# A change to a kernel

A Trainium2 kernel in Tile for eight cores. Each change is traced through the code before it is run; then its result is given, and at the end why.

## The inputs

From the reference program:

~~~python
D_MODEL = 1024
BATCH = 1
SEQ = 256
DEPTH = 2
HEAD_DIM = 64
N_HEADS_A = 4
N_HEADS_B = 6
N_HEADS_C = 6
WIDTH_A = N_HEADS_A * HEAD_DIM
WIDTH_B = N_HEADS_B * HEAD_DIM
WIDTH_C = N_HEADS_C * HEAD_DIM
MIX_WIDTH = WIDTH_A + WIDTH_B + WIDTH_C
DIFF_DIM = HEAD_DIM // 2
ROPE_THETA = 500000.0
ROPE_FRACTION = 4
Q_BLOCK = 128
DILATED_CONFIGS = ((128, 1), (512, 4), (2048, 16))
SW_BLOCK = 64
GRID_W = 64
NA_ROWS_MAX = 8
NA_COLS = 16
D_FF_DENSE = 2816
N_EXPERTS = 8
TOP_K = 2
D_FF_EXPERT = 3584
N_DENSE = (DEPTH + 1) // 2
N_MOE = DEPTH // 2
DEEPNORM_ALPHA = (2 * DEPTH) ** 0.25
DEEPNORM_BETA = (8 * DEPTH) ** -0.25
LN_EPS = 1e-5
NEG = -1e30
kernel_name = 'hybrid_diff_dilated_natten_moe_encoder'
_drawn_inputs = setup_float32
def setup_float32(seed: int = 0) -> dict:
    key = jax.random.key(0)
    ks = jax.random.split(key, 18)
    D = D_MODEL
    f32 = jnp.float32
    def nrm(k, shape, scale):
        return jax.random.normal(k, shape, f32) * scale
    col_scale = np.ones(3 * MIX_WIDTH, np.float32)
    off = 0
    for w in (WIDTH_A, WIDTH_B, WIDTH_C):
        col_scale[off + 2 * w: off + 3 * w] = DEEPNORM_BETA
        off += 3 * w
    return {
        'x': nrm(ks[0], (BATCH, SEQ, D), 1.0),
        'w_in': nrm(ks[1], (DEPTH, D, 3 * MIX_WIDTH), D ** -0.5) * jnp.asarray(col_scale),
        'w_out': nrm(ks[2], (DEPTH, MIX_WIDTH, D), MIX_WIDTH ** -0.5 * DEEPNORM_BETA),
        'beta_mix': 1.0 + nrm(ks[3], (DEPTH, MIX_WIDTH), 0.02),
        'diff_lambda': nrm(ks[4], (DEPTH, 4, DIFF_DIM), 0.1),
        'diff_norm_g': 1.0 + nrm(ks[5], (DEPTH, HEAD_DIM), 0.02),
        'na_rpb': nrm(ks[6], (DEPTH, N_HEADS_C, 2 * NA_ROWS_MAX - 1, 2 * NA_COLS - 1), 0.02),
        'ln1_g': 1.0 + nrm(ks[7], (DEPTH, D), 0.02),
        'ln1_b': nrm(ks[8], (DEPTH, D), 0.02),
        'ln2_g': 1.0 + nrm(ks[9], (DEPTH, D), 0.02),
        'ln2_b': nrm(ks[10], (DEPTH, D), 0.02),
        'ffn_w_gate': nrm(ks[11], (N_DENSE, D, D_FF_DENSE), D ** -0.5),
        'ffn_w_up': nrm(ks[12], (N_DENSE, D, D_FF_DENSE), D ** -0.5),
        'ffn_w_down': nrm(ks[13], (N_DENSE, D_FF_DENSE, D), D_FF_DENSE ** -0.5 * DEEPNORM_BETA),
        'moe_w_router': nrm(ks[14], (N_MOE, D, N_EXPERTS), D ** -0.5),
        'moe_w_gate': nrm(ks[15], (N_MOE, N_EXPERTS, D, D_FF_EXPERT), D ** -0.5),
        'moe_w_up': nrm(ks[16], (N_MOE, N_EXPERTS, D, D_FF_EXPERT), D ** -0.5),
        'moe_w_down': nrm(ks[17], (N_MOE, N_EXPERTS, D_FF_EXPERT, D), D_FF_EXPERT ** -0.5 * DEEPNORM_BETA),
    }
def setup_float32(seed=0):
    import zlib
    import numpy as np
    out = dict(_drawn_inputs(seed))
    spreads = {}
    factors = {'beta_mix': 7.239, 'diff_lambda': 3.895, 'diff_norm_g': 8.0, 'na_rpb': 64.0}
    for name, (base, spread) in spreads.items():
        noise = np.random.default_rng([zlib.crc32(name.encode()), seed]).standard_normal(out[name].shape)
        drawn = base * np.exp(spread * noise) if base else spread * noise
        out[name] = __import__('jax').numpy.asarray(drawn.astype(out[name].dtype))
    for name, factor in factors.items():
        out[name] = (out[name] * factor).astype(out[name].dtype)
    return out
def setup_inputs():
    return {k: jnp.asarray(v).astype(jnp.bfloat16) for k, v in setup_float32(0).items()}
~~~

## The kernel

This version passes the check below. Parts that the changes do not touch are left out, as marked.

~~~python
import math
import numpy as np
import ml_dtypes
import concourse.bass as bass
from concourse import mybir
BF = mybir.dt.bfloat16
F32 = mybir.dt.float32
I32 = mybir.dt.int32
ALU = mybir.AluOpType
AF = mybir.ActivationFunctionType
AX = mybir.AxisListType
ALL = [list(range(8))]
NEG = -1e30
ALPHA = 4 ** 0.25
EPS = 1e-5
GUW = 10752
NMIN = 48
S8 = ("core_a", "core_b", "hbm")
def input_shard_spec():
    return {
        "w_out": (None, S8, None),
        "beta_mix": (None, S8),
        "ffn_w_gate": (None, None, S8),
        "ffn_w_up": (None, None, S8),
        "ffn_w_down": (None, S8, None),
        "moe_w_gate": (None, None, None, S8),
        "moe_w_up": (None, None, None, S8),
        "moe_w_down": (None, None, S8, None),
    }
def _bf(a):
    return np.ascontiguousarray(np.asarray(a, np.float32).astype(ml_dtypes.bfloat16))
def _kind(core):
    return "A" if core < 2 else ("B" if core < 5 else "C")
def _log_table():
    logs = np.log(np.array([1.0, 2.0, 3.0]))
    best = None
    for c in np.linspace(-2, 2, 8001):
        v = (logs + c).astype(np.float32)
        q = v.astype(ml_dtypes.bfloat16).astype(np.float32)
        d = q - v
        err = d.max() - d.min()
        if best is None or err < best[0]:
            best = (err, q)
    return best[1]
# ... lines 45 to 97 left out
    def bits(a):
        return np.ascontiguousarray(a.reshape(8, 128, -1).astype(np.float32)).view(np.uint16)
    tab = np.concatenate([_bf(perm).view(np.uint16), bits(rope), _bf(bias).reshape(8, 128, 512).view(np.uint16), bits(flags)], 2)
    return np.ascontiguousarray(tab).view(np.float32)
def kernel(tc, ins, outs):
    nc = tc.nc
    out = outs[0]
    V, A, G, T = nc.vector, nc.scalar, nc.gpsimd, nc.tensor
# ... lines 106 to 123 left out
    with contextlib.ExitStack() as es:
# ... lines 125 to 133 left out
        def after(dma, marker):
            if marker is not None:
                tc.add_manual_dep(dma.ins, marker.ins.name, mybir.DependencyInfo(
                    mybir.DependencyClass.Sync, mybir.DependencyReason.DATA), reason="prefetch")
        def order(ins, prev):
            tc.add_manual_dep(ins.ins, prev.ins.name, mybir.DependencyInfo(
                mybir.DependencyClass.NoSync, mybir.DependencyReason.SCHED_ONLY), reason="order")
        def bcast(outt, int_, **kw):
            with tc.collective(replica_groups=ALL, shared_outs=[outt], sems=1) as cc:
                (recv,) = cc.sems
                inc = cc.remote_dma_broadcast_einops(outt, int_, remote_sem=recv, **kw)
                cc.wait_inc(recv, inc, acquire=[outt])
        SPD = nc.sync.dma_start
        pid = nc.sync.partition_id()
        ge2 = (pid + 6) // 8
        ge5 = (pid + 3) // 8
        qoff = pid * 128 + ge2 * 512 + ge5 * 768
        st = ge2 * 128 + 256
        chead = (pid - 5) * ge5 * 2
        E = [mg.tile([128, GUW], BF, name=f"E{i}", tag="mg") for i in range(2)]
        wins = [E[i][:, 0:3072].rearrange("p (j k f) -> p j k f", j=3, k=8) for i in range(2)]
        wgF = E[0][:, 3072:5888].rearrange("p (k f) -> p k f", k=8)
        wuF = E[0][:, 5888:8704].rearrange("p (k f) -> p k f", k=8)
        wdF = E[1][:, 3072:6144].rearrange("p (k f) -> p k f", k=3)
        wo = [E[0][:, 8704:9728], E[1][:, 6144:7168]]
        def load_win(l, j):
            return SPD(wins[l][:, j], ins["w_in"][l].rearrange("(k p) f -> p k f", p=128)[:, :, bass.ds(qoff + j * st, 128)])
        x = ins["x"]
        pidV = nc.vector.partition_id()
        AD = nc.scalar.dma_start
        tiny = cp.tile([128, 1], F32, name="tiny")
        V.memset(tiny[:], 0.0)
        def table(fn, marker=None):
            t_ = sm.tile([128, 1], F32, name="tt")
            a_ = A.activation(t_[:], tiny[:], fn)
            after(a_, marker)
            return a_
        tb0 = table(AF.Exp)
        cb = cp.tile([128, 320], BF, name="cb")
        ident, jrev = cb[:, 0:128], cb[:, 128:256]
        selt = cb[:, 256:320].rearrange("p (c m) -> p c m", c=2)
        xtok = sp.tile([128, 2, 1024], BF, name="xtok", tag="rcv")
        SPD(xtok[:, 0, :], x[0, 0:128, :])
        SPD(cb[:], d_cb[:, :])
        SPD(xtok[:, 1, :], x[0, 128:256, :])
        load_win(0, 1)
        load_win(0, 0)
        tabf = sp.tile([128, 848], F32, name="tab")
        d_tab2 = d_tab[bass.ds(pid, 1), :, :].rearrange("o p f -> (o p) f")
        SPD(tabf[:, 0:576], d_tab2[:, 0:576])
        tab = tabf[:].bitcast(BF)
        perm = tab[:, 0:128]
        rope = tabf[:, 64:576].rearrange("p (a f) -> p a f", a=2)
        cbias = tab[:, 1152:1664].rearrange("p (c k) -> p c k", c=2)
        flg = tabf[:, 832:848]
        rt = ins["na_rpb"]
        rpb = [sp.tile([128, 2, 2, 256], BF, name=f"rg{l}") for l in range(2)]
        pidA = nc.scalar.partition_id()
        cheadA = (pidA - 5) * ((pidA + 3) // 8) * 2
        def load_rpb(l, hs, dma=SPD, ch=chead, cs=(0, 1), bs=(0, 1)):
            for h in hs:
                for c in cs:
                    for b in bs:
                        src = bass.AP(rt[0].tensor, (ch + h) * 465 + l * 6 * 465 + (6 - 2 * c + b) * 31 - 48, [[1, 64], [31, 4], [1, 64]])
                        d_ = dma(rpb[l][64 * b:64 * b + 64, h, c, :].rearrange("p (r k) -> p r k", r=4), src)
                        if dma is AD:
                            after(d_, tb0)
            return d_
        load_rpb(0, (0,), AD, cheadA)
        SPD(tabf[:, 576:848], d_tab2[:, 576:848])
        load_win(0, 2)
        load_rpb(0, (1,))
        dl = cp.tile([128, 2, 128], BF, name="dl")
        AD(dl[:], ins["diff_lambda"].rearrange("l a d -> l (a d)").partition_broadcast(128))
        bet = cp.tile([128, 2], BF, name="bet")
        AD(bet[:], ins["beta_mix"].rearrange("l p -> p l"))
        gn = cp.tile([128, 2], BF, name="gn")
        for h in range(2):
            AD(gn[64 * h:64 * h + 64, :], ins["diff_norm_g"].rearrange("l p -> p l"))
        SPD(wo[0], ins["w_out"][0])
        SPD(wgF, ins["ffn_w_gate"][0].rearrange("(k p) f -> p k f", p=128))
        xres_b = sp.tile([128, 256], BF, name="xres_b")
        for q in range(4):
            SPD(xres_b[32 * q:32 * q + 32, :], x[0, bass.ds(pid * 32, 32), 256 * q:256 * q + 256])
        SPD(wuF, ins["ffn_w_up"][0].rearrange("(k p) f -> p k f", p=128))
        selqt = cp.tile([4, 128], BF, name="selqt")
        SPD(selqt[:], d_selq[:, :])
        lnp = sp.tile([4, 4, 2, 256], BF, name="lnp", tag="xa")
        for i, nm in enumerate(("ln1_g", "ln1_b", "ln2_g", "ln2_b")):
            SPD(lnp[:, i], ins[nm].rearrange("l (q f) -> q l f", q=4))
        cf = cp.tile([128, 776], F32, name="cf")
        SPD(cf[:], d_cf[:, :])
        identf, onesb, iota, onesf = cf[:, 0:128], cf[:, 128:256], cf[:, 256:768], cf[:, 768:776]
        SPD(wdF[:, 0:2, :], ins["ffn_w_down"][0, 0:256, :].rearrange("(k p) f -> p k f", p=128))
        SPD(wdF[0:96, 2, :], ins["ffn_w_down"][0, 256:352, :])
        pending = []
        def q_(cost, fn):
            pending.append((cost, fn))
        def issue(budget, marker):
            while pending and pending[0][0] <= budget:
                cost, fn = pending.pop(0)
                budget -= cost
                after(fn(), marker)
        def issue_upto(n, marker):
            while pending and not (len(wgus) == n and pending[0][0] == 1.39 and len(pending) % 6 == 0):
                cost, fn = pending.pop(0)
                after(fn(), marker)
        wr = cp.tile([128, 8, 8], BF, name="wr")
        mb = cp.tile([128, 512], BF, name="mb")
        g2b = cp.tile([128, 2, 128], BF, name="g2b")
        upper, ones_b = mb[:, 0:128], mb[:, 128:256]
        aI = mb[:, 256:512].rearrange("p (i m) -> p i m", i=2)
        wdp = mw.tile([128, 4, 1024], BF, name="wdp")
        wgus = []
        def ld_gu(e, nm, o, h):
            if o == 0 and h == 0:
                w = mg.tile([128, GUW], BF, name="wgu", tag="mg")
                wgus.append(w)
            ks = slice(4 * h, 4 * h + 4)
            wv = wgus[e][:, 0:7680].rearrange("p (k f) -> p k f", k=8)
            d_ = SPD(wv[:, ks, o:o + 448], ins[nm][0, e].rearrange("(k p) f -> p k f", p=128)[:, ks])
            if o and h:
                merges.append((e, lambda wv=wv: G.tensor_copy(wv[:, :, 448:512], wv[:, :, 896:960])))
            return d_
        def ld_dn(e, a, n):
            return SPD(wgus[e][:, 7680:10752].rearrange("p (k f) -> p k f", k=3)[:, a:a + n], ins["moe_w_down"][0, e, a * 128:(a + n) * 128, :].rearrange("(k p) f -> p k f", p=128))
        merges = []
        def merge_upto(e, marker):
            while merges and merges[0][0] <= e:
                m_i = merges.pop(0)[1]()
                after(m_i, marker)
                if "xg" in marks and e > 2:
                    order(m_i, marks["xg"])
        for j in (1, 0, 2):
            q_(1.46, lambda j=j: load_win(1, j))
        q_(0.8, lambda: SPD(wo[1], ins["w_out"][1]))
        for e in range(8):
            for nm, o in (("moe_w_gate", 0), ("moe_w_up", 512)):
                for h in range(2):
                    q_(1.39, lambda e=e, nm=nm, o=o, h=h: ld_gu(e, nm, o, h))
                    if e == 0 and o == 0:
                        for c in range(2):
                            for b in range(2):
                                q_(0.2, lambda h=h, c=c, b=b: load_rpb(1, (h,), cs=(c,), bs=(b,)))
            q_(0.8, lambda e=e: ld_dn(e, 2, 1))
            q_(1.6, lambda e=e: ld_dn(e, 0, 2))
            if e == 2:
                for t in range(2):
                    q_(1.6, lambda t=t: SPD(wdp[64 * t:64 * t + 64], ins["moe_w_down"][0].rearrange("(j two) r d -> two r j d", two=2)[t, 384:448]))
                q_(0.45, lambda: SPD(wr[:], ins["moe_w_router"][0].rearrange("(k p) e -> p k e", p=128)))
                q_(0.36, lambda: SPD(mb[:], d_mb[:, :]))
                for i_, nm in enumerate(("ln2_g", "ln2_b")):
                    q_(0.2, lambda i_=i_, nm=nm: SPD(g2b[:, i_, :], ins[nm][1:2, bass.ds(pid * 128, 128)].rearrange("o d -> (o d)").partition_broadcast(128)))
        zero = cp.tile([128, 128], BF, name="zero")
        zmov = cp.tile([128, 512], BF, name="zmov")
        V.memset(zero[:], 0.0)
        V.memset(zmov[:], 0.0)
        marks = {}
        def warm(n, marker):
            pool_, tg_ = (pm, "m") if marks.get("pb_closed") else (pb, "big")
            wt_ = pool_.tile([128, 512], F32, name="warm", tag=tg_)
            for _ in range(n):
                after(T.matmul(wt_[:], zero[:], zmov[:], start=True, stop=True), marker)
        issue(1.5, None)
        warm(6, None)
        xT = sp.tile([128, 8, 256], BF, name="xT", tag="xc")
        for half in range(2):
            tp = pm.tile([128, 4, 256], BF, name="tp0", tag="m")
            for c in range(2):
                for k in range(4):
                    T.transpose(tp[:, k, c * 128:(c + 1) * 128], xtok[:, c, (half * 4 + k) * 128:(half * 4 + k + 1) * 128], ident)
            mk = V.tensor_copy(xT[:, half * 4:half * 4 + 4, :], tp[:])
            warm(1 + 2 * half, mk)
        nlam, fvec, dfs = [], [], []
        def make_lam(l):
            li = 0.8 - 0.6 * math.exp(-0.3 * l)
            pr = sm.tile([128, 2, 32], F32, name="pr")
            d4 = dl[:, l, :].rearrange("p (a b d) -> p a b d", a=2, b=2)
            V.tensor_tensor(pr[:], d4[:, :, 0, :], d4[:, :, 1, :], op=ALU.mult)
            ss = sm.tile([128, 2], F32, name="ss")
            V.tensor_reduce(ss[:], pr[:], axis=AX.X, op=ALU.add)
            ee = sm.tile([128, 2], F32, name="ee")
            A.activation(ee[:], ss[:], AF.Exp)
            df = cp.tile([128, 1], F32, name=f"df{l}")
            V.scalar_tensor_tensor(df[:], ee[:, 1:2], -li, ee[:, 0:1], op0=ALU.add, op1=ALU.subtract)
            nl = cp.tile([128, 1], F32, name=f"nlam{l}")
            nlam.append(nl)
            dfs.append(df)
        def finish_lam(l, mk):
            li = 0.8 - 0.6 * math.exp(-0.3 * l)
            after(G.tensor_tensor(nlam[l][:], dfs[l][:], flg[:, 0:1], op=ALU.mult), mk)
            t0 = sm.tile([128, 1], F32, name="t0")
            after(G.tensor_scalar(t0[:], gn[:, l:l + 1], 1.0 - li, -1.0, op0=ALU.mult, op1=ALU.add), mk)
            G.tensor_scalar(t0[:], t0[:], flg[:, 0:1], 1.0, op0=ALU.mult, op1=ALU.add)
            fv = cp.tile([128, 1], F32, name=f"fv{l}")
            G.tensor_tensor(fv[:], t0[:], bet[:, l:l + 1], op=ALU.mult)
            fvec.append(fv)
        vx = [sp.tile([128, 2, 2, 65], BF, name=f"vx{i}") for i in range(1)]
        V.memset(vx[0][:, :, :, 64:65], 1.0)
        lnb = sp.tile([128, 4, 2, 256], BF, name="lnb")
        def make_lnb(mk):
            for i in range(4):
                ps = pb.tile([128, 512], F32, name="ps", tag="big")
                after(T.matmul(ps[:], selqt[:], lnp[:, i].rearrange("p a f -> p (a f)"), start=True, stop=True), mk)
                A.copy(lnb[:, i].rearrange("p a f -> p (a f)"), ps[:])
        mhalf = cp.tile([128, 1], F32, name="mhalf")
        V.memset(mhalf[:], -0.5)
        make_lam(0)
        make_lam(1)
        jrevC = sp.tile([128, 128], BF, name="jrevC")
        def attention(l, mov, stat):
            w = wins[l]
            w_out = wo[l]
            qkr = []
            qk = [pm.tile([128, 256], F32, name="qk%d" % i, tag="m") for i in (1, 0)]
            def project(i, ks):
                for k in ks:
                    mm_i = T.matmul(qk[1 - i][:], w[:, i, k, :], mov(k), start=(k == 0), stop=(k == 7))
                return mm_i
            def rotate(i):
                bf = sp.tile([128, 256], BF, name="qkb%d" % i, tag="qkb%d" % i)
                A.copy(bf[:], qk[1 - i][:])
                t1 = sp.tile([128, 256], F32, name="t1", tag="t1%d" % i)
                V.tensor_tensor(t1[:], qk[1 - i][:], rope[:, 0, :], op=ALU.mult)
                rp = pm.tile([128, 256], F32, name="rp", tag="m")
                T.matmul(rp[:], perm, bf[:], start=True, stop=True)
                t2 = sp.tile([128, 256], F32, name="t2", tag="t2%d" % i)
                V.tensor_tensor(t2[:], rp[:], rope[:, 1, :], op=ALU.mult)
                r = sp.tile([128, 256], BF, name="qkr%d" % i, tag="qkr%d" % i)
                (G if l == 0 and i else V).tensor_tensor(r[:], t1[:], t2[:], op=ALU.add)
                qkr.append(r)
                if l == 0 and i == 1:
                    A.activation(jrevC[:], jrev, AF.Copy, scale=flg[:, 2:3])
            first = project(1, range(1))
            project(1, range(1, 8))
            if l:
                project(0, range(5))
                rotate(1)
                project(0, range(5, 8))
            else:
                project(0, range(8))
                rotate(1)
            rotate(0)
            kr, qr = qkr
            def values():
                v_ps = pm.tile([128, 2, 128], F32, name="v_ps", tag="m")
                for c in range(2):
                    for k in range(8):
                        v_i = T.matmul(v_ps[:, c, :], stat(k, c), w[:, 2, k, :], start=(k == 0), stop=(k == 7))
                        if l == 0:
                            order(v_i, marks["s"])
                return v_ps
            if l:
                v_ps = values()
            v_sb = vx[0]
            qm = sp.tile([128, 2, 2, 256], BF, name="qm", tag="qm")
            for m in range(2):
                V.tensor_scalar(qm[:, 0, m, :], qr[:], flg[:, 3 + m:4 + m], None, op0=ALU.mult)
            for m in range(2):
                qm_i = A.activation(qm[:, 1, m, :], qr[:], AF.Copy, scale=flg[:, 5 + m:6 + m])
            if l:
                A.copy(v_sb[:, :, :, 0:64], v_ps[:].rearrange("p c (h d) -> p c h d", h=2))
            else:
                finish_lam(0, qm_i)
                finish_lam(1, qm_i)
            p_sb = [sp.tile([128, 2, 2, 256], BF, name="p_sb%d" % h, tag="p_sb%d" % h) for h in range(2)]
            nmx = [[sm.tile([128, 2], F32, name="nmx%d%d" % (h, m)) for m in range(2)] for h in range(2)]
            small = lambda nm: [sm.tile([128, 2], F32, name=nm + str(h)) for h in range(2)]
            s1, an, rs, s0c, ssq, bas, fac = (small(nm) for nm in ("s1", "an", "rs", "s0c", "ssq", "bas", "fac"))
            pT = sp.tile([128, 2, 2, 2, 256], BF, name="pT", tag="pT")
            osq = [sp.tile([128, 64], F32, name="osq%d" % c, tag="osq%d" % c) for c in range(2)]
            o0 = [sp.tile([128, 2, 64], F32, name="o0%d" % h, tag="t1%d" % h) for h in range(2)]
            ow = [sp.tile([128, 2, 64], F32, name="ow%d" % h, tag="t2%d" % h) for h in range(2)]
            on = sp.tile([128, 2, 2, 64], BF, name="on", tag="on")
            ms_ = tc.manual_schedule(engines={mybir.EngineType.DVE, mybir.EngineType.Activation})
            ms_.__enter__()
            pts = {}
            def score(h, m):
                s_ps = pb.tile([128, 2, 256], F32, name="s_ps", tag="big")
                for c in range(2):
                    T.matmul(s_ps[:, c, :], jrev, cbias[:, c, :], start=True, stop=False)
                    T.matmul(s_ps[:, c, :], jrevC[:], rpb[l][:, h, c, :], start=False, stop=False)
                    marks["s"] = T.matmul(s_ps[:, c, :], qm[:, h, m, c * 128:(c + 1) * 128], kr[:], start=False, stop=True)
                V.tensor_reduce(nmx[h][m][:], s_ps[:], axis=AX.X, op=ALU.max, negate=True)
                if l == 0 and (h, m) == (1, 1):
                    v_ps = values()
                    A.copy(v_sb[:, :, :, 0:64], v_ps[:].rearrange("p c (h d) -> p c h d", h=2))
                for c in range(2):
                    A.activation(p_sb[h][:, m, c, :], s_ps[:, c, :], AF.Exp, bias=nmx[h][m][:, c:c + 1])
            def flip(h, m):
                pts[h, m] = pm.tile([128, 2, 256], BF, name="pt_ps", tag="m")
                for c in range(2):
                    for kc in range(2):
                        T.transpose(pts[h, m][:, kc, c * 128:(c + 1) * 128], p_sb[h][:, m, c, kc * 128:(kc + 1) * 128], ident)
                (A.copy if h else V.tensor_copy)(pT[:, h, m], pts[h, m][:])
            o_l = {}
            def weigh(h, m):
                o_l[h, m] = pb.tile([128, 2, 65], F32, name="o_ps", tag="big")
                for c in range(2):
                    for kc in range(2):
                        mko = T.matmul(o_l[h, m][:, c, :], pT[:, h, m, kc, c * 128:(c + 1) * 128], v_sb[:, kc, h, :], start=(kc == 0), stop=(kc == 1))
                return mko
            def first_map(h):
                V.tensor_scalar(an[h][:], o_l[h, 0][:, :, 64], nlam[l][:], None, op0=ALU.mult)
                V.tensor_copy(s1[h][:], o_l[h, 0][:, :, 64])
                V.scalar_tensor_tensor(s0c[h][:], s1[h][:], flg[:, 1:2], s1[h][:], op0=ALU.mult, op1=ALU.mult)
                (A.copy if h else V.tensor_copy)(o0[h][:], o_l[h, 0][:, :, 0:64])
            def inv(h):
                V.reciprocal(rs[h][:], o_l[h, 1][:, :, 64])
            def amp(h):
                V.tensor_tensor(an[h][:], an[h][:], rs[h][:], op=ALU.mult)
            def mix(h):
                for c in range(2):
                    V.scalar_tensor_tensor(ow[h][:, c, :], o_l[h, 1][:, c, 0:64], an[h][:, c:c + 1], o0[h][:, c, :], op0=ALU.mult, op1=ALU.add)
            def square(h):
                for c in range(2):
                    V.scalar_tensor_tensor(osq[c][:], ow[h][:, c, :], 1.0, ow[h][:, c, :], op0=ALU.mult, op1=ALU.mult, accum_out=ssq[h][:, c:c + 1])
            def norm(h):
                V.scalar_tensor_tensor(bas[h][:], ssq[h][:], flg[:, 8:9], s0c[h][:], op0=ALU.mult, op1=ALU.add)
                if h == 0:
                    G.tensor_tensor(fac[h][:], bas[h][:], mhalf[:].to_broadcast([128, 2]), op=ALU.pow)
                else:
                    V.reciprocal(bas[h][:], bas[h][:])
                    table(AF.Sqrt)
                    A.activation(fac[h][:], bas[h][:], AF.Sqrt)
                    if l:
                        table(AF.Exp)
            def scale_o(h):
                V.tensor_tensor(on[:, :, h, :], ow[h][:], fac[h][:].rearrange("p (c o) -> p c o", o=1).to_broadcast([128, 2, 64]), op=ALU.mult)
# ... lines 463 to 497 left out
            ot_ps = pm.tile([128, 256], BF, name="ot_ps", tag="m")
            for c in range(2):
                T.transpose(ot_ps[:, c * 128:(c + 1) * 128], on[:, c].rearrange("p h d -> p (h d)"), ident)
            oT = sp.tile([128, 256], BF, name="oT", tag="oT")
            V.tensor_scalar(oT[:], ot_ps[:], fvec[l][:], None, op0=ALU.mult)
            ms_.__exit__(None, None, None)
            return first, lambda c, hf, ps: T.matmul(ps, oT[:, c::2], w_out[:, hf * 512:(hf + 1) * 512], start=True, stop=True)
        def rs_ln(proj, xres, gi, nm, npre, pool=None):
            src = sp.tile([128, 2, 1024], BF, name="src", tag="src")
            for hf in range(2):
                for c in range(2):
                    ps = pm.tile([128, 512], F32, name="part", tag="m")
                    pj_i = proj(c, hf, ps[:])
                    mk = (V.tensor_copy if c == 0 else A.copy)(src[:, c, hf * 512:(hf + 1) * 512], ps[:])
            issue(npre, mk)
            if nm != "b":
                warm(3, pj_i)
            if nm == "c":
                router_bias(mk)
            if nm == "b":
                warm(5, mk)
            if nm == "a":
                make_lnb(mk)
            rcv = sp.tile([128, 2, 1024], BF, name="rcv" + nm, tag="rcv")
            with tc.collective(replica_groups=ALL, shared_outs=[rcv[:]], sems=2) as cc:
                incs = [cc.remote_dma_broadcast_einops(rcv[:, :, 512 * i:512 * i + 512], src[:, :, 512 * i:512 * i + 512], remote_sem=cc.sems[i], rearrange="R (S t) c f -> S (R t) c f") for i in range(2)]
                for i in range(2):
                    cc.wait_inc(cc.sems[i], incs[i], acquire=[rcv[:, :, 512 * i:512 * i + 512]])
            stp = pm.tile([128, 2], F32, name="stp", tag="m")
            T.matmul(stp[:], onesb, flg[:, 11:13], start=True, stop=False)
            y = pm.tile([128, 256], F32, name="y", tag="m")
            for q in range(4):
                for c in range(2):
                    mky = T.matmul(y[32 * q:32 * q + 32, :], selt[:, c, :], rcv[:, c, 256 * q:256 * q + 256], start=(c == 0), stop=(c == 1))
            marks["src"] = mk
            warm(4 if nm == "b" else 3, mky)
            z = sp.tile([128, 256], F32, name="z", tag="z")
            st2 = sm.tile([128, 2], F32, name="st2")
            V.scalar_tensor_tensor(z[:], xres[:], ALPHA, y[:], op0=ALU.mult, op1=ALU.add, accum_out=st2[:, 0:1])
            junk = sp.tile([128, 256], F32, name="junk", tag="zg")
            A.activation(junk[:], z[:], AF.Square, accum_out=st2[:, 1:2])
            if nm == "c":
                raw_logits(z)
            T.matmul(stp[:], onesb, st2[:], start=False, stop=True)
            var = sm.tile([128, 1], F32, name="var")
            mean = sm.tile([128, 2], F32, name="mean")
            mk = V.tensor_copy(mean[:], stp[:])
            if nm != "c":
                warm(4 if nm == "a" else 5, mk)
            V.scalar_tensor_tensor(var[:], mean[:, 0:1], mean[:, 0:1], mean[:, 1:2], op0=ALU.mult, op1=ALU.subtract, reverse1=True)
            rstd = sm.tile([128, 1], F32, name="rstd" + nm)
            G.tensor_tensor(rstd[:], var[:], mhalf[:], op=ALU.pow)
            g_, b_ = lnb[:, 2 * (gi % 2), gi // 2, :], lnb[:, 2 * (gi % 2) + 1, gi // 2, :]
            zg = sp.tile([128, 256], F32, name="zg", tag="zg")
            V.scalar_tensor_tensor(zg[:], z[:], mean[:, 0:1], g_, op0=ALU.subtract, op1=ALU.mult)
            xb = (pool or sp).tile([128, 256], BF, name="xb", tag="xb")
            def make_xb(mk):
                after(V.scalar_tensor_tensor(xb[:], zg[:], rstd[:], b_, op0=ALU.mult, op1=ALU.add), mk)
            if nm == "c":
                return xb, mean, rstd, make_xb
            make_xb(None)
            def residual():
                xn = (pool or sp).tile([128, 256], F32, name="xn" + nm, tag="xn" + nm)
                V.scalar_tensor_tensor(xn[:], zg[:], rstd[:], b_, op0=ALU.mult, op1=ALU.add)
                return xn
            return xb, residual
        wrf = cp.tile([128, 8, 8], F32, name="wrf")
        iob = cp.tile([128, 256], BF, name="iob")
        lgb = cp.tile([32, 2, 8], F32, name="lgb")
        def router_bias(mk):
            after(G.tensor_copy(iob[:], iota[:, 0:256]), mk)
            tr = []
            for i in range(2):
                t_ps = pm.tile([128, 2, 128], BF, name="t_ps", tag="m")
                for j in range(2):
                    after(T.transpose(t_ps[:, j, :], lnb[:, i, 1, j * 128:(j + 1) * 128], ident), mk)
                t_ = sp.tile([128, 2, 128], BF, name="trp", tag=("xs", "junk2")[i])
                A.copy(t_[:], t_ps[:])
                tr.append(t_)
            gq = tr[0][:].rearrange("p j (q t) -> p q j t", q=4)[:, :, :, 0:8]
            V.tensor_tensor(wrf[:].rearrange("p (q j) e -> p q j e", j=2), wr[:].rearrange("p (q j) e -> p q j e", j=2), gq, op=ALU.mult)
            warm(3, mk)
            lb = pm.tile([32, 2, 8], F32, name="lb", tag="m")
            for i in range(2):
                for k in range(8):
                    q, j = k // 2, k % 2
                    T.matmul(lb[:, i, :], tr[i][:, j, 32 * q:32 * q + 32], wr[:, k, :], start=(k == 0), stop=(k == 7))
            A.copy(lgb[:], lb[:])
        lgp = []
        def raw_logits(z):
            tf_ps = pm.tile([128, 2, 128], F32, name="tf_ps", tag="m")
            for j in range(2):
                T.transpose(tf_ps[:, j, :], z[:, j * 128:(j + 1) * 128], identf)
            zT = mw.tile([128, 2, 128], F32, name="zT")
            marks["zT"] = V.tensor_copy(zT[:], tf_ps[:])
            lg = pm.tile([32, 8], F32, name="lg", tag="m")
            lgp.append((lg, zT))
        def gather_T(xb, nm, need_stat, npre):
            tp = pm.tile([128, 2, 128], BF, name="tp", tag="m")
            for j in range(2):
                T.transpose(tp[:, j, :], xb[:, j * 128:(j + 1) * 128], ident)
            xs = sp.tile([128, 256], BF, name="xs", tag="xs")
            mk = V.tensor_copy(xs[:].rearrange("p (q j t) -> p j q t", q=4, j=2), tp[:].rearrange("p j (q t) -> p j q t", q=4))
            issue(npre, mk)
            warm(4 if nm == "a" else 3, mk)
            xa = sp.tile([128, 8, 256], BF, name="xa" + nm, tag="xa")
            with tc.collective(replica_groups=ALL, shared_outs=[xa[:]], sems=2) as cc:
                incs = [cc.remote_dma_broadcast_einops(xa[:, :, 128 * i:128 * i + 128], xs[:, 128 * i:128 * i + 128], remote_sem=cc.sems[i], repeat="R p f -> S p R f") for i in range(2)]
                for i in range(2):
                    cc.wait_inc(cc.sems[i], incs[i], acquire=[xa[:, :, 128 * i:128 * i + 128]])
            mov = lambda k: xa[:, :, k * 32:(k + 1) * 32]
            if not need_stat:
                return mov, None
            xc = sp.tile([128, 8, 256], BF, name="xc" + nm, tag="xc")
            xav = xa[:].rearrange("p r (k t) -> p k r t", k=8)
            for i in range(4):
                (A.copy if i == 3 else V.tensor_copy)(xc[:, 2 * i:2 * i + 2, :].rearrange("p k (r t) -> p k r t", r=8), xav[:, 2 * i:2 * i + 2])
            stat = lambda k, c: xc[:, k, c * 128:(c + 1) * 128]
            return mov, stat
        _, proj = attention(0, lambda k: xT[:, k, :], lambda k, c: xT[:, k, c * 128:(c + 1) * 128])
        xres0 = sp.tile([128, 256], F32, name="xres0", tag="xres0")
        G.tensor_copy(xres0[:], xres_b[:])
        xb, res = rs_ln(proj, xres0, 0, "a", 5.3)
        mov, _ = gather_T(xb, "a", False, 7.0)
        xn = res()
        hF = sp.tile([128, 3, 256], BF, name="hF")
        hps = [pm.tile([128, 2, 256], F32, name="hp", tag="m") for _ in range(3)]
        hqs = [pb.tile([128, 2, 256], F32, name="hq", tag="big") for _ in range(3)]
        for half in range(2):
            for fc in range(3):
                n = 128 if fc < 2 else 96
                for wt, hp in ((wgF, hps[fc]), (wuF, hqs[fc])):
                    for k in range(4 * half, 4 * half + 4):
                        T.matmul(hp[0:n, 0, :], wt[:, k, fc * 128:fc * 128 + n], mov(k), start=(k == 0), stop=(k == 7))
        for fc in range(3):
            n = 128 if fc < 2 else 96
            hp, hq = hps[fc], hqs[fc]
            th = sp.tile([128, 256], F32, name="th", tag=("z", "th1")[fc % 2])
            lastsilu = A.activation(th[0:n, :], hp[0:n, 0, :], AF.Silu)
            V.tensor_tensor(hF[0:n, fc, :], th[0:n, :], hq[0:n, 0, :], op=ALU.mult)
        table(AF.Exp, lastsilu)
        def proj_ffn(c, hf, ps):
            for fc in range(3):
                n = 128 if fc < 2 else 96
                T.matmul(ps, hF[0:n, fc, c::2], wdF[0:n, fc, hf * 512:(hf + 1) * 512], start=(fc == 0), stop=(fc == 2))
        xb, res = rs_ln(proj_ffn, xn, 1, "b", 5.0)
        mov, stat = gather_T(xb, "b", True, 15.7)
        xn = res()
        _, proj = attention(1, mov, stat)
        xb, meanc, rstdc, make_xb = rs_ln(proj, xn, 2, "c", 4.0, mw)
        lg, zT = lgp[0]
        for k in range(8):
            q, j = k // 2, k % 2
            T.matmul(lg[:], zT[:, j, 32 * q:32 * q + 32], wrf[:, k, :], start=(k == 0), stop=(k == 7))
        warm(4, marks["zT"])
        lgs = sm.tile([32, 8], F32, name="lgs")
        V.scalar_tensor_tensor(lgs[:], lgb[:, 0, :], meanc[0:32, 0:1], lg[:], op0=ALU.mult, op1=ALU.subtract, reverse1=True)
        mk = V.scalar_tensor_tensor(lgs[:], lgs[:], rstdc[0:32, :], lgb[:, 1, :], op0=ALU.mult, op1=ALU.add)
        make_xb(mk)
        cl = cp.tile([128, 2, 8], F32, name="cl")
        xt1 = mw.tile([128, 2, 1024], BF, name="xt1")
        with tc.collective(replica_groups=ALL, shared_outs=[cl[:], xt1[:]], sems=2) as cc:
            s0, s1 = cc.sems
            i0 = cc.remote_dma_broadcast_einops(cl[:], lgs[:], remote_sem=s0, repeat="R (t c) f -> S (R t) c f", sizes={"c": 2})
            inc = 0
            for q in range(4):
                inc += cc.remote_dma_broadcast_einops(xt1[:, :, 256 * q:256 * q + 256], xb[32 * q:32 * q + 32, :], remote_sem=s1, repeat="R (t c) f -> S (R t) c f", sizes={"c": 2})
            cc.wait_inc(s0, i0, acquire=[cl[:]])
            cc.wait_inc(s1, inc, acquire=[xt1[:]])
        early.close()
        pbs.close()
        marks["pb_closed"] = True
        pg = es.enter_context(tc.psum_pool(name="pg", bufs=1))
        sp = es.enter_context(tc.sbuf_pool(name="moe", bufs=1))
        GU = []
        for i in range(4):
            t = pg.tile([128, 2, 256], F32, name=f"gu{i}")
            GU.append(t)
        def zero_gu(ts, mk):
            for t in ts:
                after(T.matmul(t[:].rearrange("p a f -> p (a f)"), zero[:], mb[:], start=True, stop=True), mk)
        zero_gu(GU, mk)
        m8 = sm.tile([128, 2, 8], F32, name="m8")
        M = sm.tile([128, 2, 8], BF, name="M")
        for c in range(2):
            V.max(m8[:, c, :], cl[:, c, :])
        mk = V.tensor_tensor(M[:], cl[:], m8[:, :, 1:2].to_broadcast([128, 2, 8]), op=ALU.is_ge)
        issue_upto(6, mk)
        warm(2, mk)
        Mc = sm.tile([128, 8], F32, name="Mc")
        V.tensor_tensor(Mc[:], M[:, 0, :], M[:, 1, :], op=ALU.add)
        Eb = sm.tile([128, 16], BF, name="Eb")
        V.memset(Eb[:], 0.0)
        eb_i = V.tensor_tensor_scan(Eb[:, 1:9], onesf[:, 0:8], Mc[:], 0.0, op0=ALU.mult, op1=ALU.add)
        nm1 = sm.tile([128, 2], F32, name="nm1")
        after(V.tensor_scalar(nm1[:], m8[:, :, 0], -1.0, None, op0=ALU.mult), eb_i)
        ca = sm.tile([128, 2, 8], F32, name="ca")
        for c in range(2):
            ex_i = A.activation(ca[:, c, :], cl[:, c, :], AF.Exp, bias=nm1[:, c:c + 1])
        table(AF.Silu, ex_i)
        pos = pm.tile([128, 2, 8], F32, name="pos", tag="m")
        cnt = pm.tile([128, 16], F32, name="cnt", tag="m")
        T.matmul(cnt[:, 0:8], ones_b, Eb[:, 0:8], start=True, stop=True)
        T.matmul(cnt[:, 8:16], ones_b, M[:, 0, :], start=True, stop=False)
        T.matmul(cnt[:, 8:16], ones_b, M[:, 1, :], start=False, stop=True)
        T.matmul(pos[:].rearrange("p c e -> p (c e)"), upper, M[:].rearrange("p c e -> p (c e)"), start=True, stop=False)
        T.matmul(pos[:, 0, :], ones_b, Eb[:, 0:8], start=False, stop=False)
        T.matmul(pos[:, 1, :], ones_b, Eb[:, 0:8], start=False, stop=False)
        T.matmul(pos[:, 1, :], ones_b, M[:, 0, :], start=False, stop=True)
        pm1 = sm.tile([128, 2, 8], F32, name="pm1")
        mkp = V.scalar_tensor_tensor(pm1[:], pos[:], 1.0, M[:], op0=ALU.add, op1=ALU.mult)
        ci = sp.tile([1, 16], I32, name="ci")
        V.tensor_scalar(ci[:, 8:16], cnt[0:1, 8:16], float(NMIN), 256.0, op0=ALU.max, op1=ALU.min)
        V.tensor_scalar(ci[:, 0:8], cnt[0:1, 0:8], 0.0, 512.0, op0=ALU.max, op1=ALU.min)
        warm(4, mkp)
        hl = sm.tile([128, 2, 2, 2], F32, name="hl")
        ph, pl = hl[:, 0, 0, :], hl[:, 0, 1, :]
        V.tensor_reduce(ph, pm1[:], axis=AX.X, op=ALU.max)
        V.tensor_reduce(pl, pm1[:], axis=AX.X, op=ALU.add)
        V.tensor_tensor(pl, pl, ph, op=ALU.subtract)
        P = sp.tile([128, 2, 512], BF, name="P", tag="obP")
        P2 = sp.tile([128, 2, 512], BF, name="P2")
        for sh in range(2):
            hs = slice(sh * 256, sh * 256 + 256)
            if sh:
                G.tensor_scalar(hl[:, 1], hl[:, 0], 256.0, None, op0=ALU.subtract)
            for c in range(2):
                V.tensor_scalar(P2[:, c, hs], iob[:], hl[:, sh, 1, c:c + 1], None, op0=ALU.is_equal)
                V.tensor_scalar(P[:, c, hs], iob[:], hl[:, sh, 0, c:c + 1], None, op0=ALU.is_equal)
            marks["P%d" % sh] = V.tensor_tensor(P[:, :, hs], P[:, :, hs], P2[:, :, hs], op=ALU.add)
        xgp = sp.tile([128, 8, 768], BF, name="xgp", tag="xgp")
        Y = [pm.tile([128, 2, 256], F32, name="yacc", tag="m") for _ in range(4)]
        def gather(sh, kps):
            for kp in kps:
                gp = Y[kp]
                for kk in range(2):
                    k = 2 * kp + kk
                    for c in range(2):
                        marks["gu"] = T.matmul(gp[:, kk, :], xt1[:, c, k * 128:(k + 1) * 128], P[:, c, sh * 256:sh * 256 + 256], start=(c == 0), stop=(c == 1))
                cp_i = (V.tensor_copy if kp % 2 == 0 else A.copy)(xgp[:, 2 * kp:2 * kp + 2, sh * 256:sh * 256 + 256], gp[:])
                if kp % 2 == 0:
                    order(cp_i, marks["P1"])
        gather(0, range(4))
        gather(1, range(4))
        merge_upto(0, marks["P0"])
        after(G.memset(xgp[:, :, 512:768], 0.0), marks["P0"])
        merge_upto(2, marks["P0"])
        PGT = sp.tile([128, 4, 2, 128], BF, name="PGT")
        gs = sp.tile([128, 4], F32, name="gs")
        ghb = sp.tile([128, 2, 2], BF, name="ghb")
        xr = cp.tile([128, 2, 128], F32, name="xr")
        def gates(mk):
            after(V.tensor_tensor(ca[:], ca[:], M[:], op=ALU.mult), mk)
            gh = sm.tile([128, 2], F32, name="gh")
            den = sm.tile([128, 2], F32, name="den")
            gj = sm.tile([128, 8], F32, name="gj")
            for c in range(2):
                V.scalar_tensor_tensor(gj[:], pm1[:, c, :], ph[:, c:c + 1], ca[:, c, :], op0=ALU.is_equal, op1=ALU.mult, accum_out=gh[:, c:c + 1])
            V.tensor_reduce(den[:], ca[:], axis=AX.X, op=ALU.add)
            V.reciprocal(den[:], den[:])
            V.tensor_tensor(gh[:], gh[:], den[:], op=ALU.mult)
            V.tensor_copy(ghb[:, :, 0], gh[:])
            V.tensor_scalar(ghb[:, :, 1], gh[:], -2.0, 1.0, op0=ALU.mult, op1=ALU.add)
            xt1v = xt1[:, :, bass.ds(pidV * 128, 128)]
            after(V.tensor_scalar(xr[:], xt1v, ALPHA, None, op0=ALU.mult), mk)
            after(V.tensor_scalar(g2b[:, 0, :], g2b[:, 0, :], 32.0, None, op0=ALU.mult), mk)
        def regs(ap, eng, lo, hi):
            return nc.values_load_multi_w_load_instructions(
                ap, engines=[eng], min_val=lo, max_val=hi,
                skip_runtime_bounds_check_because="clamped to this range on the vector engine")[1]
        ET = mybir.EngineType
        nP = regs(ci[0:1, 8:16], ET.PE, 1, 256)
        oA = regs(ci[0:1, 0:8], ET.Activation, 0, 512)
        oV = regs(ci[0:1, 0:8], ET.DVE, 0, 512)
        oG = regs(ci[0:1, 0:8], ET.Pool, 0, 512)
        ypk = sp.tile([128, 8, 768], BF, name="ypk")
        h_all = [sp.tile([128, 4, 256], BF, name=f"h{i}") for i in range(2)]
        for i in range(2):
            after(G.memset(h_all[i][64 - 64 * i:128 - 64 * i, 3, :], 0.0), marks["P0"])
        yp_last = [None]
        xgs = {0: xgp}
        def make_xg(e):
            if e < 8 and e not in xgs:
                xgs[e] = sp.tile([128, 8, 256], BF, name="xgs", tag="xgs%d" % (e % 3))
                if e <= 1:
                    V.tensor_copy(xgs[e][:], xgp[:, :, bass.ds(oV[e], 256)])
                else:
                    marks["xg"] = G.tensor_copy(xgs[e][:], xgp[:, :, bass.ds(oG[e], 256)])
        def gate_up(e):
            w = wgus[e]
            xg = xgs[e]
# ... lines 789 to 793 left out
            for pr in range(2):
# ... lines 795 to 802 left out
                sg = sp.tile([128, 2, 256], F32, name="sg", tag="sg%d" % pr)
# ... lines 804 to 844 left out
        rya = [sp.tile([128, 8, 256], BF, name=f"rya{i}", tag=("xgs0", "xgs1")[i]) for i in range(2)]
# ... lines 846 to 850 left out
        pgt_ps = pm.tile([128, 4, 2, 128], BF, name="pgt_ps", tag="m")
        gs_ps = pm.tile([128, 4], F32, name="gs_ps", tag="m")
# ... lines 853 to 862 left out
        ys = sp.tile([128, 4, 128], BF, name="ys")
        for i in range(4):
            acc = pm.tile([128, 128], F32, name="acc", tag="m")
# ... lines 866 to 871 left out
        f_ps = [pm.tile([128, 128], F32, name="f_ps", tag="m") for _ in range(2)]
        zf = sp.tile([128, 2, 128], F32, name="zf")
        zq = sp.tile([128, 2, 128], F32, name="zq")
        stf = sp.tile([128, 2, 2], F32, name="stf")
# ... lines 876 to 883 left out
        sta = sp.tile([128, 8, 4], F32, name="sta")
        bcast(sta[:], stf[:].rearrange("p a c -> p (a c)"), repeat="R p f -> S p R f")
        sts = sp.tile([128, 4], F32, name="sts")
        V.tensor_reduce(sts[:], sta[:].rearrange("p r f -> p f r"), axis=AX.X, op=ALU.add)
        fmean = sp.tile([128, 2], F32, name="fmean")
        A.mul(fmean[:], sts[:, 0:2], 1.0 / 1024)
        m2 = sp.tile([128, 2], F32, name="m2")
        V.scalar_tensor_tensor(m2[:], sts[:, 0:2], -1.0 / 1024, sts[:, 0:2], op0=ALU.mult, op1=ALU.mult)
        V.scalar_tensor_tensor(m2[:], sts[:, 2:4], 1024.0 * EPS, m2[:], op0=ALU.add, op1=ALU.add)
        rstd = sp.tile([128, 2], F32, name="frstd")
        rc_i = V.reciprocal(m2[:], m2[:])
        A.activation(rstd[:], m2[:], AF.Sqrt)
        fs = sp.tile([128, 2, 128], BF, name="fs")
# ... lines 897 to 900 left out
        fa = sp.tile([128, 2, 8, 128], BF, name="fa", tag="xgs2")
# ... lines 902 to 909 left out
~~~

## The check

Each version is built for the chip and then run in the instruction-level simulator with its race detector on. The run must end, and the outputs must be finite and agree with the reference within bounds. A version can fail by a data race, a semaphore race, a deadlock, NaN or inf, wrong values, a read of memory that it has not written, or a refusal by the build. The simulator fills memory that was never written with NaN and refuses most reads of bytes that still belong to an earlier tile. Tile gives a tile its slot at its first write; tiles of one tag take their slots in the order in which the code first writes them, while other ready work may be reordered; a deadlock over slots is found when the kernel is built. The race detector takes semaphore waits and drains, with what follows from them, as order. Queue order serves between TensorE's matmuls and transposes, except in the row-tile case below; on another engine it does not order a compute instruction's write after an earlier compute instruction's read, whatever the distance. It also counts as data races, when nothing orders them, two engines on one PSUM bank and 32-partition quadrant, reads included; two matmuls from different row tiles of one tiling mode into one bank and quadrant; and two Pool instructions in which different Q7 cores both read or both write the same 16 partitions, the cores being counted from each operand's start partition. A wait on an engine's compute instruction covers its earlier compute instructions. Most reads of SBUF or PSUM bytes last written under another tensor's name are refused, padding included.

## Change 1, to the kernel above

~~~diff
--- before.py
+++ after.py
@@ -280,6 +280,7 @@
             if e == 2:
                 for t in range(2):
                     q_(1.6, lambda t=t: SPD(wdp[64 * t:64 * t + 64], ins["moe_w_down"][0].rearrange("(j two) r d -> two r j d", two=2)[t, 384:448]))
+            if e == 1:
                 q_(0.45, lambda: SPD(wr[:], ins["moe_w_router"][0].rearrange("(k p) e -> p k e", p=128)))
                 q_(0.36, lambda: SPD(mb[:], d_mb[:, :]))
                 for i_, nm in enumerate(("ln2_g", "ln2_b")):
~~~

### Trace

1. The one hunk inserts `if e == 1:` between the `wdp` closures and those for `wr`, `mb` and the two halves of `g2b`. The `wdp` pair stays under `if e == 2:`. The four entries (costs 0.45, 0.36, 0.2, 0.2) move from after expert 2's group in `pending` to after expert 1's. The tiles touched are `wr`, `mb`, `g2b` (pool `cp`) and, through the order, `wdp` (pool `mw`) and the `wgu` tiles (tag "mg"). No shape, index, PSUM bank or explicit semaphore changes.

2. List layout. Four entries come first (three `load_win` at 1.46, `wo[1]` at 0.8). Expert 0 gives 6+8 entries and every later expert 6. Expert 1 now gives 6+4, and expert 2 gives 6+2 where it gave 6+6. The total is unchanged, and everything from expert 3 on is the same 30 entries.

3. Early budgets, unaffected because the moved entries lie further on. `issue(1.5, None)` pops one `load_win`. Budget 5.3 pops 1.46, 1.46, 0.8, 1.39 and leaves 0.19, so 0.2 stops it. Budget 7.0 pops four 0.2, 1.39, four 0.2, 1.39, 1.39, 0.8 and leaves 0.43. Budget 5.0 pops 1.6, 1.39, 1.39 and leaves 0.62. The head is then expert 1's `moe_w_up` h=0.

4. Budget 15.7 in `gather_T(xb, "b", True, 15.7)`. Expert 1's remainder costs 1.39+1.39+0.8+1.6 = 5.18, leaving 10.52. Before, expert 2 cost 7.96, leaving 2.56, and one `wdp` half left 0.96. After, the moved four cost 1.21, leaving 9.31; expert 2 leaves 1.35, and `wdp` at 1.6 stops it. So `wr`, `mb`, `g2b` are issued here, and the first `wdp` half is no longer issued here.

5. Budget 4.0 in `rs_ln(proj, xn, 2, "c", 4.0, mw)`. Before: 1.6, 0.45, 0.36, 0.2, 0.2 left 1.19, below 1.39. After: 1.6 and 1.6 leave 0.8, below 1.39. Both orders end with expert 3's first gate half at the head, `len(wgus) == 3` and 30 entries pending. The distribution of weight tiles meets again at this point.

6. Does the modulus in `issue_upto` now miss its stop? The test is `len(wgus) == n and pending[0][0] == 1.39 and len(pending) % 6 == 0`. For n=6, expert 5's first pop makes the list 17 long with six `wgus`; its other five pops bring 12, and the head is expert 6's 1.39 entry. 12 % 6 is 0, so it stops exactly there, as before. The moved entries are already gone and cannot shift the remainder.

7. Is `wr` written before its first read? `issue(npre, mk)` precedes `router_bias(mk)`, whose `V.tensor_tensor(wrf[:]..., wr[:]..., gq...)` is the first read. The write is now traced one collective earlier, so Tile sees a write followed by a read and puts the DMA completion wait on it. The `lb` matmuls follow it likewise.

8. `mb` is first read in `zero_gu(GU, mk)` and later through `upper` and `ones_b`; `g2b` is read in `gates`, with an in-place scale by `V.tensor_scalar(g2b[:, 0, :], ...)`. Both are far after the traced DMA. No earlier access to any of the three exists in the printed code, so the earlier write overtakes no reader. Each is a `cp` tile with its own name, and no printed line gives its slot to another tile.

9. Could the moved DMAs block the SP queue? Their marker is now the `xs` copy of gather b, the same marker that the expert 1 and 2 loads around them carry. That copy depends on nothing they produce, so no cycle arises. They read only inputs and `d_mb`, and `pid` is held on SP already.

10. `wdp` half 0 now waits on the later part copy in `rs_ln` "c". Its printed use is only the tile declaration and these DMAs; the readers lie in the left-out expert lines, after both halves are traced. The two halves write partitions 0-63 and 64-127, which are disjoint.

11. Order of "mg" first writes stays E0, E1, experts 0, 1, 2, and so on. Expert 2's tile is still first written within gather b, only behind four small DMAs. `merges` keeps its order, because each closure appends at its own pop. The left-out part of attention (463-497) and the expert lines are not judged.

12. Weighing: the riskiest new access is the earlier `wr` load, closed by the tracked write preceding the `router_bias` read. The riskiest count is the `issue_upto(6, mk)` stop, closed by the identical 30 remaining entries. The forecast is that the version passes, with only DMA timing changed.

Verdict before the run: it passes the check (chance of passing: 95 in 100).

### Result

The version passed the check.

## Why change 1 passed

A near version read memory that it had not written, or went out of bounds:

~~~text
concourse.bass_interp.WorkerFailure: Worker process crashed during simulation: 1 (exit code 1), 2 (exit code 1), 5 (exit code 1), 7 (exit code 1), 8 (exit code 1)
Worker 1 raised RuntimeError: Attempt to read data for sbuf tensor mb_175 (id: 23) accessed memory that's uninitialized
(The other workers' errors are in this exception's `raised`, and on stderr.)
~~~

From that version to this one:

~~~diff
--- before.py
+++ after.py
@@ -281,4 +281,5 @@
                 for t in range(2):
                     q_(1.6, lambda t=t: SPD(wdp[64 * t:64 * t + 64], ins["moe_w_down"][0].rearrange("(j two) r d -> two r j d", two=2)[t, 384:448]))
+            if e == 1:
                 q_(0.45, lambda: SPD(wr[:], ins["moe_w_router"][0].rearrange("(k p) e -> p k e", p=128)))
                 q_(0.36, lambda: SPD(mb[:], d_mb[:, :]))
@@ -641,5 +642,5 @@
                 n = 128 if fc < 2 else 96
                 T.matmul(ps, hF[0:n, fc, c::2], wdF[0:n, fc, hf * 512:(hf + 1) * 512], start=(fc == 0), stop=(fc == 2))
-        xb, res = rs_ln(proj_ffn, xn, 1, "b", 4.2)
+        xb, res = rs_ln(proj_ffn, xn, 1, "b", 5.0)
         mov, stat = gather_T(xb, "b", True, 15.7)
         xn = res()
~~~

What could break is whether `mb` is loaded at all before `zero_gu(GU, mk)`, which uses `mb[:]` as a matmul operand. `issue` pops an entry only while `pending[0][0] <= budget`, and `issue_upto(6, mk)` comes after that read. This rule comes from the code.

The near version shows the miss. With 4.2 in `rs_ln` "b", 1.6 and 1.39 are popped and expert 1's second gate half stays. The 15.7 budget then pays 6.57 for the rest of expert 1 and 7.96 for expert 2, leaving 1.17, too little for a `wdp` half at 1.6. The budget of 4.0 pays both halves and `wr` (0.45), leaving 0.35, and `mb` costs 0.36. No DMA for `mb` is traced before the read, which matches "sbuf tensor mb_175 ... uninitialized".

In this version 5.0 pops one more gate half. Then 15.7 pays 5.18 and leaves 10.52, and the entries moved under `if e == 1:` come next, so `SPD(mb[:], d_mb[:, :])` is issued in gather "b", a whole collective early and with 9.31 left after all four. By this arithmetic either hunk alone puts the load before the read; the 5.0 alone is the original passing kernel, and the move with 4.2 was not run.

On a chip. No chip run of this version is shown, and a pass in the simulator leaves that open.

The trace in hindsight. The forecast was right. Step 4 decided it, with steps 5 and 8: the recount gives the same 10.52, 9.31 and 1.35, and in the earlier order 2.56, 0.96 and 1.19. The 30 remaining entries and the stop at 12 in step 6 also recount. The trace established that `mb` is issued, but did not say how small a budget cut would push its load past `zero_gu`. Steps 10 and 11 left the `wdp` readers and the left-out attention lines unjudged; the pass settles both for the simulator.

To carry over. When entries move in a cost-budgeted prefetch list, or a budget changes, run the remaining budget through every `issue` call and check that each tile's load is popped before the code that first reads it.
